# A change to a kernel

A Trainium2 kernel in raw Bass. Each change is traced through the code before it is run; then its result is given, and at the end why.

## The inputs

From the reference program:

~~~python
D_MODEL = 1024
BATCH = 1
SEQ = 256
DEPTH = 1
HEAD_DIM = 64
ATTN_GROUPS = ((128, 1), (512, 4), (2048, 16))
N_GROUPS = len(ATTN_GROUPS)
ATTN_HEADS_PER_GROUP = 4
ATTN_GROUP_WIDTH = ATTN_HEADS_PER_GROUP * HEAD_DIM
Q_BLOCK = 128
ROPE_THETA = 10000.0
RWKV_HEADS = 8
RWKV_WIDTH = RWKV_HEADS * HEAD_DIM
DECAY_LORA = 32
ICLR_LORA = 32
GATE_LORA = 96
RWKV_GN_EPS = 64e-5
D_FF = 4 * D_MODEL
PLE_DIM = 256
NORM_EPS = 1e-6
ATTN_QKV_COLS = 3 * N_GROUPS * ATTN_GROUP_WIDTH
RWKV_SPLITS = (RWKV_WIDTH, 2 * RWKV_WIDTH, 3 * RWKV_WIDTH,
               3 * RWKV_WIDTH + DECAY_LORA, 3 * RWKV_WIDTH + DECAY_LORA + ICLR_LORA)
RWKV_COLS = 3 * RWKV_WIDTH + DECAY_LORA + ICLR_LORA + GATE_LORA
GATE_COLS = 2 * D_MODEL
IN_COLS = ATTN_QKV_COLS + RWKV_COLS + GATE_COLS
SB_HEADS = 4
DSA_HEADS = 4
NSA_HEADS = 4
BRANCH_WIDTH = 4 * HEAD_DIM
IDX_HEADS = 4
IDX_DIM = 64
DSA_TOPK = 256
CMP_LEN = 32
CMP_STRIDE = 16
CMP_HIDDEN = 128
SEL_LEN = 64
SEL_TOPN = 16
WINDOW = 512
def setup_inputs(seed=0):
    out = dict(first_inputs(seed))
    for name, value in second_inputs(seed + 1).items():
        if name != "x":
            out[name + "_2"] = value
    return out
def setup_inputs(seed=0):
    import zlib
    import numpy as np
    out = dict(_drawn_inputs(seed))
    spreads = {}
    factors = {'rwkv_k_k': 6.16,
     'rwkv_k_a': 3.393,
     'rwkv_ln_w': 3.925,
     'rwkv_ln_b': 4.059,
     'mix_post_norm': 3.843,
     'ffn_pre_norm': 4.05,
     'ffn_post_norm': 4.598,
     'ple_post_norm': 4.829,
     'norm_mix_2': 3.307,
     'cmp_pos_k_2': 8.0,
     'cmp_w1_k_2': 3.588,
     'cmp_w2_k_2': 3.198,
     'cmp_pos_v_2': 6.583,
     'norm_mem_q_2': 8.0,
     'norm_mem_kv_2': 8.0,
     'norm_ffn_2': 2.813}
    for name, (base, spread) in spreads.items():
        noise = np.random.default_rng([zlib.crc32(name.encode()), seed]).standard_normal(out[name].shape)
        drawn = base * np.exp(spread * noise) if base else spread * noise
        out[name] = __import__('jax').numpy.asarray(drawn.astype(out[name].dtype))
    for name, factor in factors.items():
        out[name] = (out[name] * factor).astype(out[name].dtype)
    return out
~~~

## The kernel

This version passes the check below. Parts that the changes do not touch are left out, as marked.

~~~python
from contextlib import ExitStack
import itertools
import math
import numpy as np
import concourse.bass as bass
from concourse import mybir
F32 = mybir.dt.float32
F32R = mybir.dt.float32r
ALU = mybir.AluOpType
ACT = mybir.ActivationFunctionType
AX = mybir.AxisListType.X
NEG = -1e30
# ... lines 13 to 92 left out
class Count:
    def __init__(self, handle):
        self.handle, self.value, self.n = handle, {}, 0
    def up(self, *name, by=1):
        self.n += by
        assert self.value.setdefault(name, self.n) == self.n, (self.handle, name)
        return self.handle
    def land(self, *name):
        return self.up(*name, by=16)
    def at(self, *name):
        assert self.value[name] if Count.known else True, name
        return self, self.value.get(name, 0)
Count.known = False
class Waits:
    def __init__(self, e):
        self.e, self.past = e, {}
    def wait_ge(self, count, value):
        if self.past.get(count, 0) < value:
            self.past[count] = value
            self.e.wait_ge(count.handle, value)
class Blank:
    def then_inc(self, sem, by=1):
        return self
    def wait_ge(self, sem, value):
        return self
# ... lines 118 to 122 left out
class Turns:
    def __init__(self):
        self.log, self.new = [], None
# ... lines 126 to 139 left out
    def beside(self, main, side, lag):
        more = self.go("side", side)
        n = 0
        while self.go("main", main):
            n += 1
            if n > lag and more:
                more = self.go("side", side)
        while more:
            more = self.go("side", side)
# ... lines 149 to 204 left out
def program(nc, A, consts, vecs, pt, out):
    with ExitStack() as ctx:
# ... lines 207 to 211 left out
        PSUM = ctx.enter_context(nc.psum_tensor("psum", [128, 8, 512], F32))
        OR, OC = 0, 6 * 2048
# ... lines 214 to 217 left out
        P = OPE + 2048
# ... lines 219 to 223 left out
        for n, (off, size) in enumerate(PARTS):
            with ExitStack() as st:
                if off:
                    st.enter_context(nc.sbuf_tensor(f"before{n}", [128, off], F32))
# ... lines 228 to 237 left out
        def view3(off, a, b):
            return view(off, a * b).rearrange("p (a b) -> p a b", a=a)
        def rview(off, n):
            size, a, x = min((size, a, m) for m, (x, (a, size)) in enumerate(zip(parts_mem, PARTS)) if a <= off and off + n <= a + size)
            return parts_mem[x][:, off - a:off - a + n]
        def rview3(off, a, b):
            return rview(off, a * b).rearrange("p (a b) -> p a b", a=a)
# ... lines 245 to 308 left out
        mHi, mLo = rview3(P + 25600, 8, 256), rview3(P + 27648, 8, 256)
        H = view3(P + 7168, 2, 1024)
        XN = view3(P + 9216, 2, 1024)
        xr = view3(P + 23552, 2, 1024)
        x_d = A["x"][0].rearrange("(i p) d -> p i d", p=128)
        gain = {"ff": view(P, 1024), "pg": view(P + 1024, 1024), "in2": view(P + 2048, 1024), "fi": view(P + 28672, 1024)}
# ... lines 315 to 320 stand in the diff
        QA = view3(P + 20736, 4, 256)
        vt = view3(P + 21760, 2, 660)
        memK = view3(P + 25128, 2, 256)
        memV = view3(P + 25640, 2, 256)
# ... lines 325 to 354 left out
        hid2 = view3(P + 11776, 22, 256)
        sl = [view(P + 2048 + 256 * i, 256) for i in range(2)]
# ... lines 357 to 362 left out
        def rslot3(n, nk, width):
            return rview3(slot_at(n), nk, width) if nk * width == 2048 else \
                rview(slot_at(n), nk * width).rearrange("p (k n) -> p k n", k=nk)
# ... lines 366 to 370 left out
                  ([(1152, 256, 0)], [128, 128]), ([(1476, 256, 0)], [128, 128]),
                  (dup(1024, 0) + dup(1408, 128), [128, 128]), (dup(1860, 0) + dup(1988, 128), [128, 128]),
                  ([(1732, 128, 0)], [128])]
        plan_f = [([(256 * n, 256, 0)], [128, 128]) for n in range(16)]
# ... lines 375 to 384 stand in the diff
                nk, width, w = self.shapes[j]
                return self.hi[j % 2][:, 0:nk * width].rearrange("p (k n) -> p k n", k=nk)
        def features(plan, W):
            return [([(W, c0, w, 0, 8, d0, 256) for c0, w, d0 in ps], (8, 256, max(d0 + w for _, w, d0 in ps))) for ps, _ in plan]
# ... lines 389 to 395 left out
             ([(w_in, 2048, 256, 0, 8, 0, 256)], (8, 256, 256))] + features(plan_qk, w_in) + gate_slots
        V_AT, QK_AT, GATE_AT = 5, 8, {2: 14, 3: 16, 0: 18, 1: 20}
        slots_2 = features(plan_2[3:], w2in) + [([(w2in, c0, w, k, 4, d0, 464) for c0, w, d0 in VP], (4, 464, 464)) for k in (0, 4)] + \
            tokens(w2in, 2128, 6)
# ... lines 400 to 413 stand in the diff
              "pg": (A["w_ple_gate"][0], [P + 11776, P + 13824, P + 15872, P + 3072], gh, gl),
              "wo2": (A["w_out_2"][0], [P + 26152, P + 28200, P + 19968, P + 17920], m2Hi, m2Lo)}
        def order_1():
# ... lines 417 to 421 left out
        gain_in = {k: count("gain_" + k) for k in ("ff", "pg", "in2", "fi")}
# ... lines 423 to 427 left out
        split_act, split_dve, split_pool = count("split_act"), count("split_dve"), count("split_pool")
        main_pe, main_act, main_dve, main_pool = [count("main_" + n) for n in ("pe", "act", "dve", "pool")]
# ... lines 430 to 439 left out
        mem_pe, mem_act, mem_dve = [count("mem_" + n) for n in ("pe", "act", "dve")]
        init_dve, init_pool = count("init_dve"), count("init_pool")
        SLOT = {}
        def parted(tag, j, first):
            if first or ST[tag].whole:
                return split_dve.at(tag, j, 0 if first else 1)
            return split_pool.at(tag, j)
        def landed(*name):
            return slot_in[SLOT[name]].at(*name) if Count.known else (slot_in[0], 0)
        def held(*name):
            return SLOT.get(name, 0)
        def sync_program(e):
# ... lines 452 to 475 left out
            def down(tag, ring, at):
# ... lines 477 to 543 left out
        def tensor_program(e, turns):
# ... lines 545 to 547 left out
            def bank(b):
                for event in free[b]:
                    q.wait_ge(*event)
                return PSUM[:, b, :]
# ... lines 552 to 579 left out
            def seam(tag, i, at_once=False):
                yield
                if at_once:
                    for _ in turn(tag, i, XN):
                        pass
                    yield
                    yield
                else:
                    yield from turn(tag, i, XN)
# ... lines 589 to 594 left out
            def head(tag, banks, freed, late):
                slots, plan = HEAD[tag]
                for i in range(2):
                    for b in range(2):
                        q.wait_ge(*seam_dve.at(head_of[tag], i, b))
                    for n in range(slots):
# ... lines 601 to 604 left out
                        off = 0
# ... lines 606 to 613 left out
                        if i == 1:
                            late(n)
                            free[banks[n]] = freed(n)
            def feature_chunk(st, j, b, widths, freed, late):
                p = bank(b)
                hi, lo_ = st.hi3(j), rslot3(held(st.tag, j), *st.shape(j)[0:2])
                off = 0
                for h, m in enumerate(widths):
                    o, c = p[0:m, 256 * h:256 * h + 256], slice(off, off + m)
                    for k in range(8):
                        q.wait_ge(*parted(st.tag, j, k < 4))
                        for i in range(2):
                            q.wait_ge(*split_act.at(st.tag, "u", i))
                        mm(o, hi[:, k, c], st.uh[:, k, :], k == 0, False)
                        mm(o, lo_[:, k, c], st.uh[:, k, :], False, False)
                        if k == 5:
                            if h == 0:
                                late()
                            yield
                    for i in range(2):
                        q.wait_ge(*split_dve.at(st.tag, "u", i))
                    for k in range(8):
                        t = mm(o, hi[:, k, c], st.ul[:, k, :], False, k == 7)
                    off += 128 if m == 128 else m
                    if h + 1 == len(widths):
                        t.then_inc(main_pe.up(st.tag, j, 1), 1)
                    if h == 0:
# ... lines 641 to 646 stand in the diff
                for s in range(n):
                    j = j0 + s
                    hi, lo_ = st.hi3(j), rslot3(held(st.tag, j), *st.shape(j)[0:2])
                    for i in range(2):
                        a = slice(128 * i, 128 * i + 128)
                        if s == 0:
                            bank(banks[i])
                        for kk in range(nk):
                            k = nk * s + kk
                            q.wait_ge(*parted(st.tag, j, kk < nk // 2))
                            t = mm3(PSUM[:, banks[i], 0:w], (st.uh[:, k, a], st.ul[:, k, a]), (hi[:, kk, 0:w], lo_[:, kk, 0:w]),
                                    k == 0, k == 7)
                            if kk == nk - 1:
                                t.then_inc(main_pe.up(st.tag, j, i), 1)
# ... lines 661 to 664 left out
                        if s == n - 1:
                            free[banks[i]] = freed(i)
            def block(tag, i, banks):
                for n in range(4):
                    wn = held(tag, n)
                    hi, lo_ = rview(WO[tag][1][n], 2048), rview(slot_at(wn), 2048)
# ... lines 671 to 683 left out
                for n in range(4):
                    hi = rview(WO[tag][1][n], 2048)
# ... lines 686 to 727 left out
            def nothing(*_):
# ... lines 729 to 1019 left out
            def attention():
                for i in range(2):
                    for hh in range(2):
# ... lines 1023 to 1066 left out
                        q.wait_ge(*main_act.at("v", 1, 1))
# ... lines 1068 to 1077 left out
            def up(tag, key, K, l, wait, freed, ring=pg):
                for i in range(2):
                    for n in range(2):
                        b = next(ring)
                        p = bank(b)
                        wait(i)
                        for k in range(K):
                            q.wait_ge(*landed(*key(k // 2)))
                            t = mm(p, l[:, k, 128 * i:128 * i + 128],
                                   slot(held(*key(k // 2)))[:, 1024 * (k % 2) + 512 * n:1024 * (k % 2) + 512 * n + 512], k == 0, k == K - 1)
                        t.then_inc(up_pe.up(tag, i, n), 1)
                        free[b] = freed(i, n)
                        yield
# ... lines 1091 to 1106 left out
                turns.go("wo", first_rows)
            turns.beside(first_rows, turn_parts("wo1", 1, mt, up_dve.at("m", 1, 1)), 1)
            turns.beside(block("wo1", 1, (1, 3)), seam("ff", 0), 9)
            def ff_in(tag):
# ... lines 1111 to 1117 stand in the diff
            turns.beside(ff_in("ff"), seam("ff", 1, True), 4)
            down_first("dn1")
            turns.beside(down_second("dn1", lambda i, n: seam_dve.at("pg", i, "pt", n)), seam_gate(0), 3)
            turns.beside(block("pg", 0, (0, 2)), seam_gate(1), 8)
            turns.beside(block("pg", 1, (1, 3)), seam("in2", 0), 10)
            st2 = ST["st2"]
# ... lines 1124 to 1127 left out
            def read2(n):
                return [main_act.at("qa", n) if n < 2 else rope_act.at("in2", n)]
            turns.beside(head("in2", (0, 1, 2), read2, lambda n: rotate2(n - 1)), seam("in2", 1, True), 4)
            def main_b():
                for n in range(3, 8):
                    yield from feature_chunk(st2, n - 3, next(pg), plan_2[n][1], read2(n), lambda n=n: rotate2(n - 1))
                yield from token_range(st2, 5, 2, 464, lambda i: [main_act.at("vt2", i), main_dve.at("vt2", i)], lambda: rotate2(7))
            turns.alone(main_b())
            pa2 = itertools.cycle((2, 3, 4))
            def up2(b, ring):
# ... lines 1138 to 1140 left out
                return up(b, lambda k: ("up2", b), 2, oC[:, 2 * b:2 * b + 2, :], wait,
                          lambda i, n: [up_dve.at(b, i, n) if b == 0 else up_dve.at(b, i, n, "read")], ring)
# ... lines 1143 to 1148 left out
            def stick():
                bs = [next(pa2) for _ in range(3)]
                p0, p1 = [bank(b) for b in bs[:2]], bank(bs[2])
                q.wait_ge(*main_act.at("qa", 1))
# ... lines 1153 to 1193 left out
                for i in range(2):
                    q.wait_ge(*main_act.at("vt2", i))
# ... lines 1196 to 1230 left out
            def dsa(i):
# ... lines 1232 to 1243 left out
                q.wait_ge(*main_dve.at("vt2", 1))
# ... lines 1245 to 1277 left out
            def nsa(i):
# ... lines 1279 to 1305 left out
                for br in (1, 2):
# ... lines 1307 to 1310 left out
                    q.wait_ge(*main_dve.at("vt2", 1))
# ... lines 1312 to 1332 left out
            def product(name, b, rhs, events, freed):
# ... lines 1334 to 1345 left out
                t.then_inc(mem_pe.up(name), 1)
# ... lines 1347 to 1352 left out
            def mem_side(i):
# ... lines 1354 to 1358 left out
                for hh in range(2):
                    for par in range(2):
                        half = half_rows[par]
                        t = mm(PSUM[:, banks[par], 256 * hh:256 * hh + 256], mq[half, hh, 128 * i:128 * i + 128], memK[half, hh, :], True, True)
                        if hh == 1:
                            t.then_inc(mem_pe.up("s", i, par), 1)
                    free[banks[par]] = [mem_dve.at("s", i, 2 + par)]
                yield
                for j in range(2):
# ... lines 1368 to 1372 left out
                    t.then_inc(mem_pe.up("t", i, j), 1)
# ... lines 1374 to 1385 left out
                t.then_inc(mem_pe.up("o", i), 1)
# ... lines 1387 to 1397 left out
            t.then_inc(mem_pe.up("v"), 1)
            free[0], free[1] = [mem_act.at("v", 0)], [mem_act.at("v", 1)]
            turns.drive(*sides)
            def mem_out(i, banks):
# ... lines 1402 to 1409 left out
                t.then_inc(mem_pe.up("y", i), 1)
# ... lines 1411 to 1417 left out
        def scalar_program(e, turns):
            q = Waits(e)
            pa, pg = itertools.cycle((2, 3, 4)), itertools.cycle((0, 1))
            def bank(b):
                return PSUM[:, b, :]
            def act(o, a, f, bias=0.0, scale=1.0, accum=None):
                if accum is None:
                    return e.activation(o, a, f, bias=bias, scale=scale)
                return e.activation(o, a, f, bias=bias, scale=scale, accum_out=accum)
            def copy(o, a):
                return e.activation(o, a, ACT.Copy)
# ... lines 1429 to 1440 left out
            def split(st, j):
# ... lines 1442 to 1444 left out
                whole, hi = slot3(held(st.tag, j), nk, width), st.hi3(j)
# ... lines 1446 to 1448 left out
                for h in range(2):
                    r = slice(nk // 2 * h, nk // 2 * (h + 1))
                    copy(hi[:, r, 0:w], whole[:, r, 0:w]).then_inc(split_act.up(st.tag, j, h), 1)
            def split_u(st, i):
# ... lines 1453 to 1455 left out
                copy(st.uh[:, :, a], uT[:, :, a]).then_inc(split_act.up(st.tag, "u", i), 1)
            head_of = {"st1": "x", "ff": "ff", "st2": "in2", "fn": "fn"}
            def head(tag, st, read):
                slots, plan = HEAD[tag]
# ... lines 1460 to 1472 left out
            def feature_chunk(st, j, widths, read):
                split(st, j + 1)
                for _ in range(2 * len(widths) - 1):
                    yield
                if len(widths) == 1:
                    yield
                q.wait_ge(*main_pe.at(st.tag, j, 1))
                read()
                yield
            def token_range(st, j0, n, read):
                nk = 8 // n
                banks = [next(pg), next(pg)]
                for s in range(n):
                    split(st, j0 + s + 1)
                    for i in range(2):
                        for _ in range(nk // 2):
                            yield
                        if s == n - 1:
                            q.wait_ge(*main_pe.at(st.tag, j0 + s, i))
                            read(i, bank(banks[i]))
            def split_wo(tag, n, *events):
                whole, hi = slot(held(tag, n)), rview(WO[tag][1][n], 2048)
# ... lines 1495 to 1497 left out
                for h in range(2):
                    c = slice(1024 * h, 1024 * h + 1024)
                    copy(hi[:, c], whole[:, c]).then_inc(wo_act.up(tag, "hi", n, h), 1)
            def split_down(tag, k, hid_at, last):
# ... lines 1502 to 1508 left out
                copy(rview(base, 1024), slot(held(tag, k // 2))[:, 1024 * (k % 2):1024 * (k % 2) + 1024]).then_inc(down_act.up(tag, "wh", k), 1)
                q.wait_ge(*hid_at(k))
                copy(rview(base + 1024, 256), hid[:, k, :]).then_inc(down_act.up(tag, "ah", k), 1)
# ... lines 1512 to 1521 left out
            for i in range(2):
                for n in range(2):
                    q.wait_ge(*ple_pe.at(i, n))
                    copy(pE[:, i, 512 * n:512 * n + 512], bank(2 + (2 * i + n) % 3)).then_inc(ple_act.up(i, n), 1)
# ... lines 1526 to 1530 left out
            def z_read(s, b):
# ... lines 1532 to 1536 left out
                for n, (p, j, m) in enumerate(pieces):
                    z = halves(bank(b))[0:p, j:j + m, :]
                    copy(ZS[s % 2][0:p, j:j + m, 1:257], z).then_inc(z_act.up(s, n, "z"), 1)
# ... lines 1540 to 1547 left out
            def rope_read(tag, n, m, b, zs):
                if n >= (2 if tag == "qk" else 4):
                    q.wait_ge(*(rope_pe.at(tag, n - 2) if tag == "qk" else rope_pool.at(tag, n - 2)))
                copy(zs, halves(bank(b))[:, 0:m, :]).then_inc(rope_act.up(tag, n), 1)
            def qkv():
# ... lines 1553 to 1555 left out
                def read_v(r, w):
                    return lambda i, p: copy(vtok[:, i, 512 * r:512 * r + w], p[:, 0:w]).then_inc(main_act.up("v", r, i), 1)
# ... lines 1558 to 1562 left out
            def gate(r):
                def read(i, p):
                    act(gates_sb[:, i, 512 * r:512 * r + 512], p, ACT.Tanh, scale=0.5).then_inc(main_act.up("g1", r, i), 1)
# ... lines 1566 to 1570 left out
            def rwkv():
# ... lines 1572 to 1574 left out
                act(zm[0:96, 13, :], zm[0:96, 13, :], ACT.Sigmoid).then_inc(rw_act.up("sg"), 1)
# ... lines 1576 to 1584 left out
                for h in range(2):
                    p = bank(next(rw_bank))
                    q.wait_ge(*rw_pe.at("g", h))
                    copy(G4[:, 512 * h:512 * h + 512], p).then_inc(rw_act.up("g", h), 1)
# ... lines 1589 to 1615 left out
                for i in range(2):
                    p = bank(next(rw_bank))
                    q.wait_ge(*rw_pe.at("vt", i))
                    copy(VT[:, i, :], p).then_inc(rw_act.up("vt", i), 1)
# ... lines 1620 to 1623 left out
                def turned():
                    q.wait_ge(*z_dve.at(z_last(6)))
                    for n in range(2):
                        p = bank(next(rw_bank))
                        q.wait_ge(*rw_pe.at("bk", n))
                        copy(BK[:, n, :], p).then_inc(rw_act.up("bk", n), 1)
                        yield
                def normed(i, p):
# ... lines 1632 to 1635 left out
                    copy(Y, p).then_inc(rw_act.up("y", i), 1)
# ... lines 1637 to 1649 left out
                for i in range(2):
# ... lines 1651 to 1654 left out
                    def chain():
                        for lv in range(6):
# ... lines 1657 to 1660 left out
                            if lv < 5:
                                copy(XA, oA).then_inc(rw_act.up("x", i, lv, 0), 1)
                                q.wait_ge(*rw_pe.at("X", i, lv, 1))
                                copy(XB, oB).then_inc(rw_act.up("x", i, lv, 1), 1)
                            else:
                                upper, lower = half_rows
                                q.wait_ge(*rw_pe.at("X", i, lv, 1))
                                copy(XB[lower], oB[lower]).then_inc(rw_act.up("x", i, lv, 1), 1)
                                copy(XA[lower], oA[lower]).then_inc(rw_act.up("xa", i), 1)
                                copy(UA[upper], oA[upper]).then_inc(rw_act.up("x", i, lv, 0), 1)
# ... lines 1671 to 1675 left out
                        copy(XB[half_rows[0]], o[half_rows[0]]).then_inc(rw_act.up("x21", i), 1)
# ... lines 1677 to 1694 left out
            def attention():
                for i in range(2):
                    for hh in range(2):
# ... lines 1698 to 1706 left out
                        for par in range(2):
                            for b0 in range(0, nb, 4):
# ... lines 1709 to 1711 left out
                                copy(at_eT[par][:, 128 * b0:128 * (b0 + k)], p[:, 0:128 * k]).then_inc(at_act.up("t", i, hh, par, b0), 1)
# ... lines 1713 to 1716 left out
                        copy(o_attn[:, hh, 128 * i:128 * i + 128], p[:, 0:128]).then_inc(at_act.up("o", i, hh), 1)
# ... lines 1718 to 1743 left out
            def seam(tag, i, events, y, x_at=None):
                for event in events:
                    q.wait_ge(*event)
                if y is not None:
                    post_square(tag, i, y)
                q.wait_ge(*seam_dve.at(tag, i, "h"))
                square(tag, i, H[:, i, :], XN[:, i, :])
                for _ in range(3):
                    yield
# ... lines 1753 to 1756 left out
            turns.beside(block(), seam("ff", 0, [wo_pe.at("wo1", "y", 0)], [bank(0), bank(2)]), 9)
            def relu2(n, b):
                if n >= 2:
                    q.wait_ge(*main_dve.at("ff", n - 2))
                act(rl[n % 2], halves(bank(b)), ACT.Relu).then_inc(main_act.up("ff", n), 1)
            def swiglu(n, b):
# ... lines 1763 to 1769 stand in the diff
                for j in range(len(st.slots)):
# ... lines 1771 to 1777 stand in the diff
            def down_second():
                for _ in range(4):
                    yield
            def seam_gate(i):
                q.wait_ge(*down_pe.at("dn1", i, 31))
# ... lines 1783 to 1789 stand in the diff
            split_wo("pg", 1)
            turns.beside(down_second(), seam_gate(0), 3)
            split_wo("pg", 2)
            split_wo("pg", 3)
            turns.beside(block(), seam_gate(1), 8)
            def seam_ple(i, banks):
# ... lines 1796 to 1798 left out
                for n in range(2):
                    act(half_of(XN, i, n), bank(banks[n]), ACT.Sigmoid).then_inc(seam_act.up("in2", i, "sg", n), 1)
# ... lines 1801 to 1804 left out
                yield from seam("in2", i, [], None)
            turns.beside(block(), seam_ple(0, (0, 2)), 10)
            st2 = ST["st2"]
            def read2(n, b):
                if n < 2:
                    copy(QA[:, 2 * n:2 * n + 2, :], halves(bank(b))).then_inc(main_act.up("qa", n), 1)
# ... lines 1811 to 1814 left out
            def read_vt(i, p):
                copy(vt[:, i, 0:256], p[:, 0:256])
                act(g12[:, 12 * i:12 * i + 12], p[:, 448:460], ACT.Tanh, scale=0.5).then_inc(main_act.up("vt2", i), 1)
# ... lines 1818 to 1825 left out
            def gates_main():
                for r in range(6):
                    def read(i, p):
                        if r >= 2:
                            q.wait_ge(*cmp_pe.at("w1"))
                        act(half_of(gate2[r // 2], i, r % 2), p, ACT.Tanh, scale=0.5).then_inc(main_act.up("g2", r, i), 1)
# ... lines 1832 to 1837 left out
            def stick():
# ... lines 1839 to 1860 left out
                copy(oC[:, 0:2, :], halves(p)).then_inc(stick_act.up("o"), 1)
# ... lines 1862 to 1868 left out
            def turn4(done_a, done_p, name, eT, W, pool):
                for j in range(W // 128):
                    p = bank(next(pool))
                    q.wait_ge(*done_p.at(name, j))
                    copy(eT[:, 512 * j:512 * j + 512], p).then_inc(done_a.up(name, j), 1)
# ... lines 1874 to 1901 left out
            def nsa(i):
# ... lines 1903 to 1911 left out
                copy(eTc[0:15, :], p[0:15, :]).then_inc(nsa_act[i].up("ct"), 1)
# ... lines 1913 to 1940 left out
            def seam_add(tag, i):
                for n in range(2):
                    q.wait_ge(*seam_dve.at(tag, i, "add", n))
                square(tag, i, H[:, i, :], XN[:, i, :])
                for _ in range(3):
                    yield
            turns.beside(block(), seam_add("mq", 0), 9)
            def product(name, b, dst):
                for _ in range(3):
                    yield
                q.wait_ge(*mem_pe.at(name))
                copy(dst, halves(bank(b))).then_inc(mem_act.up(name), 1)
# ... lines 1953 to 1956 left out
            def mem_side(i):
# ... lines 1958 to 1965 left out
                for j in range(2):
                    p = bank(next(pm[i]))
                    q.wait_ge(*mem_pe.at("t", i, j))
                    copy(eT[:, 512 * j:512 * j + 512], p).then_inc(mem_act.up("t", i, j), 1)
                yield
                p = bank(next(pm[i]))
                q.wait_ge(*mem_pe.at("o", i))
                copy(oM[:, :, 128 * i:128 * i + 128], p[:, 0:256].rearrange("p (h t) -> p h t", h=2)).then_inc(mem_act.up("o", i), 1)
# ... lines 1974 to 1977 left out
            q.wait_ge(*mem_pe.at("v"))
            for i in range(2):
                copy(memV[:, i, :], bank(i)[:, 0:256]).then_inc(mem_act.up("v", i), 1)
# ... lines 1981 to 1987 stand in the diff
            turns.alone(down_second())
            q.wait_ge(*seam_dve.at("fi", 1, "add", 1))
            square("fi", 1, H[:, 1, :], XN[:, 1, :])
        def vector_program(e, turns):
            q = Waits(e)
            pa, pg = itertools.cycle((2, 3, 4)), itertools.cycle((0, 1))
            def bank(b):
                return PSUM[:, b, :]
            tt = e.tensor_tensor
            def ts(o, a, s1, s2, op0, op1):
                return e.tensor_scalar(o, a, s1, s2, op0, op1) if op1 is not None else e.tensor_scalar(o, a, s1, None, op0)
            def stt(o, a, s, b, op0, op1):
                return e.scalar_tensor_tensor(out=o, in0=a, scalar=s, in1=b, op0=op0, op1=op1)
# ... lines 2001 to 2006 left out
            def post_norm(tag, i, y, h, hsrc):
# ... lines 2008 to 2014 left out
                for n in range(2):
                    c = slice(512 * n, 512 * n + 512)
                    stt(XN[:, i, c], y[n], rs, gain[tag][:, c], ALU.mult, ALU.mult).then_inc(seam_dve.up(tag, i, "pt", n), 1)
# ... lines 2018 to 2035 left out
            def split(st, j):
# ... lines 2037 to 2040 left out
                for h in range(2 if st.whole else 1):
                    r = slice(nk // 2 * h, nk // 2 * (h + 1))
                    q.wait_ge(*split_act.at(st.tag, j, h))
                    tt(rslot3(n, nk, width)[:, r, 0:w], slot3(n, nk, width)[:, r, 0:w], st.hi3(j)[:, r, 0:w].bitcast(F32), ALU.subtract) \
                        .then_inc(split_dve.up(st.tag, j, h), 1)
            def split_u(st, tag, i):
                a = slice(128 * i, 128 * i + 128)
                q.wait_ge(*split_act.at(st.tag, "u", i))
                if st.ul is ulr:
                    q.wait_ge(*head_pe.at(tag, 0 if i == 0 else HEAD[tag][0] - 1))
                tt(st.ul[:, :, a], uT[:, :, a], st.uh[:, :, a].bitcast(F32), ALU.subtract).then_inc(split_dve.up(st.tag, "u", i), 1)
            def head(tag, st, read, late):
                slots, plan = HEAD[tag]
# ... lines 2054 to 2065 left out
            def feature_chunk(st, j, widths, read, late):
                split(st, j + 1)
                late()
                for _ in range(2 * len(widths) - 1):
                    yield
                if len(widths) == 1:
                    yield
                read()
                yield
# ... lines 2075 to 2086 left out
            def split_wo(tag, n):
                whole, hi, lo_ = slot(held(tag, n)), rview(WO[tag][1][n], 2048), rview(slot_at(held(tag, n)), 2048)
                for h in range(2 if tag != "pg" else 1):
                    c = slice(1024 * h, 1024 * h + 1024)
                    q.wait_ge(*wo_act.at(tag, "hi", n, h))
                    tt(lo_[:, c], whole[:, c], hi[:, c].bitcast(F32), ALU.subtract).then_inc(wo_dve.up(tag, "lo", n, h), 1)
            def split_down(tag, k):
# ... lines 2094 to 2097 left out
                tt(rview(OR + 2048 * n + 1024 * (k % 2), 1024)[:, 0:640], slot(n)[:, 1024 * (k % 2):1024 * (k % 2) + 640],
                   rview(base, 1024)[:, 0:640].bitcast(F32), ALU.subtract).then_inc(down_dve.up(tag, "wl", k), 1)
# ... lines 2100 to 2105 left out
            def nothing(*_):
# ... lines 2107 to 2150 left out
            def rwkv():
# ... lines 2152 to 2192 left out
                for c in range(4):
                    s = slice(256 * c, 256 * c + 256)
                    q.wait_ge(*z_dve.at(c))
                    stt(E4[:, s], zm[:, c, :], vec("rwkv_r_k", c), KM[:, s], ALU.mult, ALU.mult).then_inc(rw_dve.up("rk", c), 1)
# ... lines 2197 to 2211 left out
                for c in range(4):
                    stt(AR[:, c, :, 0, :], v42(KK)[:, c], -1.0, v42(Qx)[:, c], ALU.mult, ALU.mult).then_inc(rw_dve.up("ar", c), 1)
# ... lines 2214 to 2365 left out
            def up(tag, events, read, ring=pg):
                for i in range(2):
                    for n in range(2):
                        p = bank(next(ring))
                        q.wait_ge(*up_pe.at(tag, i, n))
                        for event in events:
                            q.wait_ge(*event)
                        read(i, n, p)
                        yield
            def read_r(i, n, p):
                stt(half_of(mt, i, n), half_of(gates_sb, i, 2 + n), 1.0, p, ALU.add, ALU.mult).then_inc(up_dve.up("r", i, n), 1)
            def read_a(i, n, p):
                x = tm[2 * i + n]
                stt(x, half_of(gates_sb, i, n), 1.0, p, ALU.add, ALU.mult).then_inc(up_dve.up("a", i, n), 1)
# ... lines 2380 to 2397 left out
            def seam(tag, i, banks):
                q.wait_ge(*xr_in.at("xr"))
                post_norm(tag, i, [bank(b) for b in banks], H, xr)
                norm(tag, i, H[:, i, :], XN[:, i, :])
                yield
                yield from turn(tag, i, "ffn_pre_norm", uT)
            first_rows = block()
            for _ in range(3):
                turns.go("wo", first_rows)
            turns.beside(first_rows, turn_parts("wo1", 1), 1)
            turns.beside(block(), seam("ff", 0, (0, 2)), 9)
# ... lines 2409 to 2421 stand in the diff
                for j in range(len(st.slots)):
# ... lines 2423 to 2429 stand in the diff
            def down_second():
                for _ in range(4):
                    yield
            def seam_gate(i):
# ... lines 2434 to 2440 stand in the diff
            turns.beside(down_second(), seam_gate(0), 3)
            split_wo("pg", 2)
            split_wo("pg", 3)
            turns.beside(block(), seam_gate(1), 8)
# ... lines 2445 to 2454 left out
            st2 = ST["st2"]
# ... lines 2456 to 2459 left out
            turns.beside(head("in2", st2, nothing, lambda n: rotate2(n - 1)), seam_ple(1), 4)
            def read_vt(i, p):
                q.wait_ge(*main_act.at("vt2", i))
                for d in range(2):
                    e.tensor_copy(vt[:, i, 256:640].rearrange("p (n d v) -> p n d v", n=3, d=2)[:, :, d, :],
                                  p[:, 256:448].rearrange("p (n v) -> p n v", n=3)).then_inc(main_dve.up("vt2", i, d), 1)
                ts(g12[:, 12 * i:12 * i + 12], g12[:, 12 * i:12 * i + 12], 0.5, 0.5, ALU.mult, ALU.add).then_inc(main_dve.up("vt2", i, "g"), 1)
                ts(wsc[:, 4 * i:4 * i + 4], p[:, 460:464], 0.0625, None, ALU.mult, None).then_inc(main_dve.up("vt2", i), 1)
# ... lines 2468 to 2474 left out
            def read_up2(b):
                def read(i, n, p):
                    m, g = half_of(mt2, i, n), half_of(gate2[b], i, n)
                    stt(g, g, 1.0, p, ALU.add, ALU.mult).then_inc(up_dve.up(b, i, n, *(["read"] if b else [])), 1)
                    if b:
                        q.wait_ge(*up_dve.at(b, i, n, "read"))
                        q.wait_ge(*up_dve.at(b - 1, i, n))
                        tt(m, m, g, ALU.add).then_inc(up_dve.up(b, i, n), 1)
# ... lines 2483 to 2492 left out
            def stick():
# ... lines 2494 to 2506 left out
                stt(SPL, Z, 0.0, TM, ALU.max, ALU.add).then_inc(stick_dve.up("sp"), 1)
# ... lines 2508 to 2539 left out
            def dsa(i):
# ... lines 2541 to 2548 left out
                for j in range(2):
                    q.wait_ge(*main_dve.at("vt2", j))
                src = msk
                for h in range(4):
                    if h:
                        q.wait_ge(*done.at("acc", h - 1))
                    stt(acc[:, 0:W], rel[:, h, 0:W], wsc[:, 4 * i + h:4 * i + h + 1], src, ALU.mult, ALU.add).then_inc(done.up("acc", h), 1)
# ... lines 2556 to 2581 left out
            def nsa_keys():
                yield
                yield
                for h in range(2):
# ... lines 2586 to 2595 left out
                    stt(x, y, 1.0, x, ALU.add, ALU.mult).then_inc(cmp_dve.up("h", h), 1)
# ... lines 2597 to 2605 left out
            def nsa(i):
# ... lines 2607 to 2630 left out
                q.wait_ge(*main_dve.at("vt2", i, "g"))
# ... lines 2632 to 2669 left out
            def seam_add(tag, i, event, banks, name):
                q.wait_ge(*event)
                for n in range(2):
                    tt(half_of(H, i, n), half_of(H, i, n), bank(banks[n]), ALU.add).then_inc(seam_dve.up(tag, i, "add", n), 1)
                norm(tag, i, H[:, i, :], XN[:, i, :])
                yield
                yield from turn(tag, i, name, uT)
# ... lines 2677 to 2683 left out
            def mem_side(i):
# ... lines 2685 to 2688 left out
                for h in range(4):
                    q.wait_ge(*mem_pe.at("s", i, h % 2))
# ... lines 2691 to 2706 left out
            turns.drive(*sides)
            def mem_out():
                for _ in range(2):
# ... lines 2710 to 2716 stand in the diff
                q.wait_ge(*down_pe.at("dn2", i, 21))
                for n in range(2):
                    tt(half_of(H, i, n), half_of(H, i, n), bank(banks[n]), ALU.add).then_inc(seam_dve.up("fi", i, "add", n), 1)
                q.wait_ge(*seam_act.at("fi", i, "ns"))
# ... lines 2721 to 2723 left out
                stt(XN[:, i, :], H[:, i, :], rs, gain["fi"], ALU.mult, ALU.mult).then_inc(seam_dve.up("fi", i, "y"), 1)
# ... lines 2725 to 2727 left out
        def gpsimd_program(e, turns):
# ... lines 2729 to 2734 left out
            def split(st, j):
                if j == len(st.slots) or st.whole:
                    return
                nk, width, w = st.shape(j)
                r, n = slice(nk // 2, nk), held(st.tag, j)
                q.wait_ge(*split_act.at(st.tag, j, 1))
                tt(rslot3(n, nk, width)[:, r, 0:w], slot3(n, nk, width)[:, r, 0:w], st.hi3(j)[:, r, 0:w].bitcast(F32), ALU.subtract) \
                    .then_inc(split_pool.up(st.tag, j), 1)
            def head(tag, st, read, late):
                slots, plan = HEAD[tag]
# ... lines 2745 to 2753 left out
            def feature_chunk(st, j, widths, read, late):
                split(st, j + 1)
                late()
                for _ in range(2 * len(widths) - 1):
                    yield
                if len(widths) == 1:
                    yield
                read()
                yield
# ... lines 2763 to 2771 left out
            def split_wo(tag, n):
                whole, hi, lo_ = slot(held(tag, n)), rview(WO[tag][1][n], 2048), rview(OR + 2048 * held(tag, n), 2048)
                q.wait_ge(*wo_act.at(tag, "hi", n, 1))
                tt(lo_[:, 1024:2048], whole[:, 1024:2048], hi[:, 1024:2048].bitcast(F32), ALU.subtract).then_inc(wo_pool.up(tag, "lo", n), 1)
# ... lines 2776 to 2792 left out
            def nothing(*_):
# ... lines 2794 to 2859 left out
            def seam(tag, i, post, more=3):
                if post:
                    root(tag, i, "pr", "pm", 2)
                root(tag, i, "nr", "nm", 4)
                yield from steps(3)
# ... lines 2865 to 2868 left out
            turns.beside(steps(11), seam("ff", 0, True), 9)
            def ff_in(tag, down):
                st = ST[tag]
                yield from head(tag, st, nothing, nothing)
                for j in range(len(st.slots)):
                    if j + 1 == len(st.slots):
                        for k in range(2):
                            split_down(down, k)
                    yield from feature_chunk(st, j, [128, 128], nothing, nothing)
# ... lines 2878 to 2943 left out
            turns.beside(steps(2), seam("fn", 0, False), 99)
# ... lines 2945 to 2957 left out
        for f, turns in zip((gpsimd_program, scalar_program, tensor_program, vector_program), logs):
            f(Blank(), turns)
        for turns in logs:
# ... lines 2961 to 3007 left out
~~~

## The check

Each version is built for the chip and then run in the instruction-level simulator with its race detector on. The run must end, and the outputs must be finite and agree with the reference within bounds. A version can fail by a data race, a semaphore race, a deadlock, NaN or inf, wrong values, a read of memory that it has not written, or a refusal by the build. The simulator fills memory that was never written with NaN and refuses most reads of bytes that still belong to an earlier tile. The race detector takes semaphore waits and drains, with what follows from them, as order. Queue order serves between TensorE's matmuls and transposes, except in the row-tile case below; on another engine it does not order a compute instruction's write after an earlier compute instruction's read, whatever the distance. It also counts as data races, when nothing orders them, two engines on one PSUM bank and 32-partition quadrant, reads included; two matmuls from different row tiles of one tiling mode into one bank and quadrant; and two Pool instructions in which different Q7 cores both read or both write the same 16 partitions, the cores being counted from each operand's start partition. A wait on an engine's compute instruction covers its earlier compute instructions. Most reads of SBUF or PSUM bytes last written under another tensor's name are refused, padding included.

## Change 1, to the kernel above

~~~diff
--- before.py
+++ after.py
@@ -315,6 +315,7 @@
         half_rows = [slice(0, 64), slice(64, 128)]
         hid1 = view3(P + 11776, 32, 256)
         rl = [view3(P + 512 * i, 2, 256) for i in range(2)]
+        rh = [view3(P + 30208 + 512 * i, 2, 256) for i in range(2)]
         gh, gl = rview3(P + 5120, 8, 256), rview3(OU, 8, 256)
         gate2 = [view3(P + 11776 + 2048 * b, 2, 1024) for b in range(3)]
         RC = view3(P + 17920, 11, 256)
@@ -375,10 +376,16 @@
         plan_n = [([(128 * n, 128, 0), (2816 + 128 * n, 128, 128)], [128, 128]) for n in range(22)]
         VP = [(512, 256, 0), (1088, 64, 256), (1924, 64, 320), (2052, 76, 384), (1472, 4, 460)]
         class Stream:
-            def __init__(self, tag, W, slots, shapes, uh, ul, hi):
+            def __init__(self, tag, W, slots, shapes, uh, ul, hi, both=None):
                 self.tag, self.W, self.slots, self.shapes = tag, W, slots, shapes
                 self.whole = tag in ("st1", "st2")
-                self.uh, self.ul, self.hi = uh, ul, hi
+                self.uh, self.ul, self.hi, self.both = uh, ul, hi, both
+                if both is not None:
+                    self.uh, self.ul = [both[:, n, :].rearrange("p (k n) -> p k n", k=8) for n in range(2)]
+            def wide(self, j):
+                return self.both is not None and j > 0
+            def u2(self, k):
+                return self.both[:, :, 256 * k:256 * k + 256]
             def shape(self, j):
                 return self.shapes[j]
             def hi3(self, j):
@@ -400,14 +407,16 @@
         slots_f = features(plan_f[3:], A["w_ff_in"][0])
         slots_n = features(plan_n[2:], A["w_ffn_in_2"][0])
         ulr = rview3(OU, 8, 256)
+        def pair(off):
+            return rview(off, 4096).rearrange("p (s n) -> p s n", s=2)
         ST = {"st1": Stream("st1", w_in, slots_1, [s for _, s in slots_1], rview3(OR + 2048 * 3, 8, 256), ulr,
                             [rview(OR + 2048 * 4, 2048), rview(OR + 2048 * 1, 2048)]),
               "st2": Stream("st2", w2in, slots_2, [s for _, s in slots_2], rview3(OR + 2048 * 2, 8, 256), ulr,
                             [rview(OR + 2048 * 4, 2048), rview(OR + 2048 * 1, 2048)]),
-              "ff": Stream("ff", None, slots_f, [s for _, s in slots_f], rview3(P + 19968, 8, 256), rview3(P + 22016, 8, 256),
-                           [rview(P + 24064, 2048), rview(P + 26112, 2048)]),
-              "fn": Stream("fn", None, slots_n, [s for _, s in slots_n], rview3(P + 17408, 8, 256), rview3(P + 19456, 8, 256),
-                           [rview(P + 21504, 2048), rview(P + 23552, 2048)])}
+              "ff": Stream("ff", None, slots_f, [s for _, s in slots_f], None, None,
+                           [rview(P + 24064, 2048), rview(P + 26112, 2048)], pair(P + 19968)),
+              "fn": Stream("fn", None, slots_n, [s for _, s in slots_n], None, None,
+                           [rview(P + 21504, 2048), rview(P + 23552, 2048)], pair(P + 17408))}
         HEAD = {"z": (2, plan_z), "ff": (3, plan_f), "in2": (3, plan_2), "fn": (2, plan_n)}
         DOWN = {"dn1": (A["w_ff_out"][0], hid1, 32, P + 3072, P + 19968), "dn2": (A["w_ffn_out_2"][0], hid2, 22, P + 3072, P + 17408)}
         WO = {"wo1": (A["w_out"][0], [P + 15360 + 2048 * n for n in range(4)], mHi, mLo),
@@ -641,6 +650,27 @@
                         yield
                 free[b] = freed
                 yield
+            def wide_chunk(st, j, b, freed):
+                hi, lo_ = st.hi3(j), rslot3(held(st.tag, j), *st.shape(j)[0:2])
+                for i in range(2):
+                    q.wait_ge(*split_dve.at(st.tag, "u", i))
+                for h in range(2):
+                    p, c = bank(b + h), slice(128 * h, 128 * h + 128)
+                    for k in range(8):
+                        q.wait_ge(*parted(st.tag, j, k < 4))
+                        if k < 7:
+                            mm(p, hi[:, k, c], st.u2(k), k == 0, False)
+                        mm(p[:, 0:256], lo_[:, k, c], st.uh[:, k, :], False, False)
+                        if k == 7:
+                            t = mm(p, hi[:, k, c], st.u2(k), False, True)
+                        if k == 3:
+                            yield
+                    if h == 1:
+                        t.then_inc(main_pe.up(st.tag, j, 1), 1)
+                    if h == 0:
+                        yield
+                free[b] = free[b + 1] = freed
+                yield
             def token_range(st, j0, n, w, freed, late):
                 nk = 8 // n
                 banks = [next(pg), next(pg)]
@@ -1111,7 +1141,10 @@
                 yield from head(tag, (0, 1, 2), lambda n: [main_dve.at(tag, n)], nothing)
                 n = HEAD[tag][0]
                 for j in range(len(ST[tag].slots)):
-                    yield from feature_chunk(ST[tag], j, (n + j) % 4, [128, 128], [main_dve.at(tag, n + j)], nothing)
+                    if ST[tag].wide(j):
+                        yield from wide_chunk(ST[tag], j, 2 - 2 * (j % 2), [main_dve.at(tag, n + j, "x")])
+                    else:
+                        yield from feature_chunk(ST[tag], j, (n + j) % 4, [128, 128], [main_dve.at(tag, n + j)], nothing)
             def seam_gate(i):
                 yield
                 yield from turn_parts("pg", i, H, seam_dve.at("pg", i, "h"))
@@ -1763,7 +1796,16 @@
                 if n >= 2:
                     q.wait_ge(*main_dve.at("fn", n - 2))
                 act(sl[n % 2], bank(b)[:, 0:256], ACT.Sigmoid).then_inc(main_act.up("fn", n), 1)
-            def ff_in(tag, read, down, hid_at):
+            def low_sum(tag, n, b):
+                if n >= HEAD[tag][0] + 3:
+                    q.wait_ge(*main_dve.at(tag, n - 2, "x"))
+                copy(rh[n % 2], PSUM[:, b:b + 2, 256:512]).then_inc(main_act.up(tag, n, "x"), 1)
+            def swiglu_wide(n, b):
+                low_sum("fn", n, b)
+                q.wait_ge(*main_dve.at("fn", n - 2))
+                q.wait_ge(*main_dve.at("fn", n, "x"))
+                act(sl[n % 2], rl[n % 2][:, 0, :], ACT.Sigmoid).then_inc(main_act.up("fn", n), 1)
+            def ff_in(tag, read, wide, down, hid_at):
                 st = ST[tag]
                 yield from head(tag, st, lambda n: read(n, n))
                 n = HEAD[tag][0]
@@ -1771,7 +1813,8 @@
                     if j + 1 == len(st.slots):
                         for k in range(2):
                             split_down(down, k, hid_at, None)
-                    yield from feature_chunk(st, j, [128, 128], lambda: read(n + j, (n + j) % 4))
+                    yield from feature_chunk(st, j, [128, 128], lambda: wide(n + j, 2 - 2 * (j % 2)) if st.wide(j) else
+                                             read(n + j, (n + j) % 4))
             def down_first(tag, hid_at, last):
                 for k in range(2, DOWN[tag][2]):
                     split_down(tag, k, hid_at, last)
@@ -1783,7 +1826,7 @@
                 post_square("pg", i, [bank(b) for b in ((0, 2), (1, 3))[i]])
                 yield
                 yield from turn_parts("pg", i)
-            turns.beside(ff_in("ff", relu2, "dn1", lambda k: main_dve.at("ff", k // 2)),
+            turns.beside(ff_in("ff", relu2, lambda n, b: low_sum("ff", n, b), "dn1", lambda k: main_dve.at("ff", k // 2)),
                          seam("ff", 1, [wo_pe.at("wo1", "y", 1)], [bank(1), bank(3)]), 4)
             down_first("dn1", lambda k: main_dve.at("ff", k // 2), main_pe.at("ff", 12, 1))
             split_wo("pg", 0, down_pe.at("dn1", 0, 31))
@@ -1981,7 +2024,7 @@
             turns.drive(*sides)
             turns.alone(three())
             turns.beside(three(), seam_add("fn", 0), 99)
-            turns.beside(ff_in("fn", swiglu, "dn2", lambda k: main_dve.at("fn", k)), seam_add("fn", 1), 2)
+            turns.beside(ff_in("fn", swiglu, swiglu_wide, "dn2", lambda k: main_dve.at("fn", k)), seam_add("fn", 1), 2)
             down_first("dn2", lambda k: main_dve.at("fn", k), main_pe.at("fn", 19, 1))
             q.wait_ge(*seam_dve.at("fi", 0, "add", 1))
             square("fi", 0, H[:, 0, :], XN[:, 0, :])
@@ -2409,13 +2452,32 @@
             def relu2(n, b):
                 q.wait_ge(*main_act.at("ff", n))
                 tt(hid1[:, 2 * n:2 * n + 2, :], halves(bank(b)), rl[n % 2], ALU.mult).then_inc(main_dve.up("ff", n), 1)
+            def sums(tag, n, b):
+                if n >= 2:
+                    q.wait_ge(*main_dve.at(tag, n - 2))
+                q.wait_ge(*main_act.at(tag, n, "x"))
+                tt(rl[n % 2], PSUM[:, b:b + 2, 0:256], rh[n % 2], ALU.add).then_inc(main_dve.up(tag, n, "x"), 1)
+            def relu2_wide(n, b):
+                sums("ff", n, b)
+                q.wait_ge(*main_dve.at("ff", n, "x"))
+                stt(hid1[:, 2 * n:2 * n + 2, :], rl[n % 2], 0.0, rl[n % 2], ALU.max, ALU.mult).then_inc(main_dve.up("ff", n), 1)
+            def swiglu_wide(n, b):
+                if n < 22:
+                    sums("fn", n, b)
+                if n - 1 > HEAD["fn"][0]:
+                    m = n - 1
+                    s, x = sl[m % 2], rl[m % 2]
+                    q.wait_ge(*main_act.at("fn", m))
+                    tt(s, s, x[:, 0, :], ALU.mult).then_inc(main_dve.up("fn", m, "a"), 1)
+                    q.wait_ge(*main_dve.at("fn", m, "a"))
+                    tt(hid2[:, m, :], s, x[:, 1, :], ALU.mult).then_inc(main_dve.up("fn", m), 1)
             def swiglu(n, b):
                 p, s = bank(b), sl[n % 2]
                 q.wait_ge(*main_act.at("fn", n))
                 tt(s, s, p[:, 0:256], ALU.mult).then_inc(main_dve.up("fn", n, "a"), 1)
                 q.wait_ge(*main_dve.at("fn", n, "a"))
                 tt(hid2[:, n, :], s, p[:, 256:512], ALU.mult).then_inc(main_dve.up("fn", n), 1)
-            def ff_in(tag, read, down):
+            def ff_in(tag, read, wide, down):
                 st = ST[tag]
                 yield from head(tag, st, lambda n: read(n, n), nothing)
                 n = HEAD[tag][0]
@@ -2423,7 +2485,8 @@
                     if j + 1 == len(st.slots):
                         for k in range(2):
                             split_down(down, k)
-                    yield from feature_chunk(st, j, [128, 128], lambda: read(n + j, (n + j) % 4), nothing)
+                    yield from feature_chunk(st, j, [128, 128], lambda: wide(n + j, 2 - 2 * (j % 2)) if st.wide(j) else
+                                             read(n + j, (n + j) % 4), nothing)
             def down_first(tag):
                 for k in range(2, DOWN[tag][2]):
                     split_down(tag, k)
@@ -2434,7 +2497,7 @@
                 post_norm("pg", i, [bank(b) for b in ((0, 2), (1, 3))[i]], H, H)
                 yield
                 yield from turn_parts("pg", i)
-            turns.beside(ff_in("ff", relu2, "dn1"), seam("ff", 1, (1, 3)), 4)
+            turns.beside(ff_in("ff", relu2, relu2_wide, "dn1"), seam("ff", 1, (1, 3)), 4)
             down_first("dn1")
             split_wo("pg", 0)
             split_wo("pg", 1)
@@ -2710,7 +2773,8 @@
                     yield
             turns.alone(mem_out())
             turns.beside(mem_out(), seam_add("fn", 0, mem_pe.at("y", 0), (0, 2), "norm_ffn_2"), 99)
-            turns.beside(ff_in("fn", swiglu, "dn2"), seam_add("fn", 1, mem_pe.at("y", 1), (1, 3), "norm_ffn_2"), 2)
+            turns.beside(ff_in("fn", swiglu, swiglu_wide, "dn2"), seam_add("fn", 1, mem_pe.at("y", 1), (1, 3), "norm_ffn_2"), 2)
+            swiglu_wide(22, 0)
             down_first("dn2")
             def final(i, banks):
                 ss, rs = norm_ss["fi", i][:, 3:4], norm_ss["fi", i][:, 4:5]
~~~

### Trace

1. Hunks in order.
   - `rh`: two [128,2,256] scratch tiles at P+30208 and P+30720, ending at P+31232.
   - `Stream`: `both`, `wide(j)`, `u2(k)`; `uh`/`ul` become halves of one 4096-word range, with `pair` at P+19968 (ff) and P+17408 (fn).
   - TensorE: `wide_chunk` on banks b and b+1; `ff_in` picks it for j > 0.
   - ScalarE: `low_sum`, `swiglu_wide`, new names `(tag, n, "x")` in `main_act`; `ff_in` takes `wide`; both calls change.
   - VectorE: `sums`, `relu2_wide`, `swiglu_wide`, new `"x"` names in `main_dve`; calls change, and `swiglu_wide(22, 0)` follows the fn `beside`.

2. Layout of `both`. `pair(P + 19968)` split by s gives s=0 at 19968 and s=1 at 22016, exactly the old `uh` and `ul`. For fn, 17408 and 19456 match as well. Does `rview` find one part holding 4096 words? `PARTS` is left out. The ranges already served (17408–19456, 17920–19968, 19456–21504, 19968–22016, 21504–23552, 22016–24064) overlap in a chain, so disjoint parts would need one part over all of them. The lookup also permits overlapping parts, so this is likely rather than proven. Writers and readers of `uh` and `ul` all go through the same slices, so the tensor name agrees.

3. The arithmetic in `wide_chunk`. `u2(k)` is [128,2,256]: columns 0:256 carry uh, 256:512 carry ul. `mm(p, hi[:, k, c], st.u2(k), k == 0, False)` puts hi·uh in the first half and hi·ul in the second; `lo_` adds lo·uh to 0:256. The sum of halves is the old three-product result. The k=0 start clears the bank's written bits and sets all 512 columns, before the first `lo_` matmul. At k=7, lo comes first and the full-width hi is last. The output is 512 fp32, one bank, which the PSUM page of the Trainium skill allows. Output 2-D against moving 3-D holds equal element counts; the `mm` helper is unseen, and this is a small build risk.

4. Operand waits on TensorE. `split_dve.at(st.tag, "u", i)` is awaited for both i, and `split_u` on VectorE itself waits for `split_act` "u", so uh is covered transitively. The hi rows 0–3 are covered through `split_dve`, rows 4–7 through `split_pool`, each of which waits for the matching `split_act`. Signals: only h=1 increments `main_pe (tag, j, 1)`, which a consumer reads after both banks, since the wait covers earlier TensorE work.

5. Banks, ff: head n=0,1,2 in banks 0,1,2; j=0 in bank 3. j=1 gives b=0 (banks 0,1; free on `main_dve` ff 0 and 1). j=2 gives b=2 (banks 2,3; free on ff 2 and 3). j=3 returns to 0,1 on `(ff, 4, "x")`; j=12 uses 2,3. Banks, fn: head in 0,1; j=0 in bank 2; j=1 in 0,1; j=2 in 2,3; j=19 in 0,1. The `bank(b + h)` call waits each bank's own event, bank 3's earlier user in fn included; that setting of `free` is left out.
   Does "x" release too early? VectorE's `sums` reads 0:256 of both banks after `q.wait_ge(*main_act.at(tag, n, "x"))`, so the ScalarE read of 256:512 is already complete. The two engines never read the pair together, and one "x" closes both reads.

6. `rh` reuse. ff n=4 writes `rh[0]`, n=5 `rh[1]`, n=6 waits `(ff, 4, "x")`. fn n=3 writes `rh[1]`, n=4 `rh[0]`, n=5 waits `(fn, 3, "x")`. The threshold `HEAD[tag][0] + 3` is 6 and 5, naming only existing events.
   `rh[0]` overlaps the wo2 hi tile P+28200..30248 by 40 words. VectorE and TensorE read that tile before fn; TensorE awaits the lo splits for its block, and ScalarE's copy follows a later `main_pe` wait, so the order follows. `gain["fi"]` ends at P+29696. Other tenants of P+30248..31232, and the SBUF end, are in left-out lines.

7. `rl` in ff. n=4 writes `rl[0]` on VectorE; its last writer was ScalarE `relu2` n=2, which VectorE awaited, and its last reader was VectorE's own n=2, awaited by `main_dve.at(tag, n - 2)`. Then `q.wait_ge(*main_dve.at("ff", n, "x"))` guards the read-after-write that the VectorE page says queue order does not guard. `stt` gives max(x,0)·x, the squared ReLU; hid1 rows 2n and 2n+1 match banks b and b+1. One PSUM input in `sums`, none in `stt`: legal.

8. `rl` and `sl` in fn, by hand.
   - n=3: VectorE `sums` into `rl[1]`; `2 > 2` is false, so nothing else, as narrow `swiglu` finished n=2. ScalarE waits (fn,1), then x3, then the sigmoid into `sl[1]`.
   - n=4: `sums` waits (fn,2); then m=3 waits `main_act` (fn,3), multiplies, waits "a", writes `hid2[:,3]` and raises (fn,3).
   - n=5: `sums` waits (fn,3) before overwriting `rl[1]`. Could ScalarE's sigmoid of n=3 still be reading it? VectorE awaited `main_act` (fn,3) in the previous call, so no.
   - n=21: sums 21 and finishes 20. `swiglu_wide(22, 0)` skips `sums` and finishes 21.

   Earlier contents of P..P+1024 in this phase are in left-out lines; ScalarE and TensorE uses are ordered by the waits, a Pool or DMA use cannot be seen.

9. Is there a cycle? ScalarE at n waits (fn,n−2), raised by VectorE's call for n−1, then x(n), which needs only ScalarE's earlier copy. VectorE's call for n waits act x(n), then `main_act` (fn,n−1), already issued earlier. ScalarE's `down_first` needs hid 21; VectorE raises it before its own `down_first`, hence no loop. The pair of `split_down` before the last chunk needs only hid 0 and 1 (fn) or n=0 (ff). A split of j+1 precedes the read of j on both engines.

10. Names and yields. `main_act` ("ff", n) no longer exists for n ≥ 4; the printed reader, `relu2`, now runs only for n ≤ 3. `main_pe` ff 12 and fn 19 still exist for `last`. `wide_chunk` yields at k=3 twice, once after h=0 and once at the end: four, equal to the three plus one in the other engines' `feature_chunk`.

11. Weighing. No printed line shows a fault. The riskiest new access is the two-bank read by ScalarE then VectorE before TensorE refills the pair; it is closed by the `main_act` "x" wait inside `sums` and `free[b] = free[b + 1] = freed`. What remains is unseen: tenants of the `rh` and `rl` bytes, the part lookup, and the 3-D moving operand. The forecast is a pass.

Verdict before the run: it passes the check (chance of passing: 79 in 100).

### Result

The version passed the check. It also gave the right result on a Trainium2 chip.

## Why change 1 passed

A near version read memory that it had not written, or went out of bounds:

~~~text
RuntimeError: Attempt to read data for sbuf tensor parts13 (id: 32) accessed memory that's potentially conflicting with
  - parts12 (line 228, 
~~~

From that version to this one:

~~~diff
--- before.py
+++ after.py
@@ -381,4 +381,6 @@
                 self.whole = tag in ("st1", "st2")
                 self.uh, self.ul, self.hi, self.both = uh, ul, hi, both
+                if both is not None:
+                    self.uh, self.ul = [both[:, n, :].rearrange("p (k n) -> p k n", k=8) for n in range(2)]
             def wide(self, j):
                 return self.both is not None and j > 0
@@ -412,7 +414,7 @@
               "st2": Stream("st2", w2in, slots_2, [s for _, s in slots_2], rview3(OR + 2048 * 2, 8, 256), ulr,
                             [rview(OR + 2048 * 4, 2048), rview(OR + 2048 * 1, 2048)]),
-              "ff": Stream("ff", None, slots_f, [s for _, s in slots_f], rview3(P + 19968, 8, 256), rview3(P + 22016, 8, 256),
+              "ff": Stream("ff", None, slots_f, [s for _, s in slots_f], None, None,
                            [rview(P + 24064, 2048), rview(P + 26112, 2048)], pair(P + 19968)),
-              "fn": Stream("fn", None, slots_n, [s for _, s in slots_n], rview3(P + 17408, 8, 256), rview3(P + 19456, 8, 256),
+              "fn": Stream("fn", None, slots_n, [s for _, s in slots_n], None, None,
                            [rview(P + 21504, 2048), rview(P + 23552, 2048)], pair(P + 17408))}
         HEAD = {"z": (2, plan_z), "ff": (3, plan_f), "in2": (3, plan_2), "fn": (2, plan_n)}
~~~

The easiest place to break was the pair of views over the same bytes. `rview` takes the smallest part that holds the requested range, so `rview(off, 4096)` may resolve to another named tensor than a 2048-word request at the same address.

The near version built `uh` and `ul` with `rview3(P + 19968, 8, 256)` and `rview3(P + 22016, 8, 256)`, while `both` came from `pair(P + 19968)`. `split_u` writes `st.uh` and `st.ul`; `wide_chunk` reads `st.u2(k)`, a slice of `both`. The addresses agree and the names need not.

The message reports a read of `parts13` that conflicts with `parts12`. Likely `parts13` is the part behind `both` and `parts12` the one written by the splits; the message does not name the views.

This version derives both halves from the pair: `self.uh, self.ul = [both[:, n, :].rearrange(...) for n in range(2)]`. Writer and reader then share one tensor. The deciding rule comes from the check: most reads of bytes last written under another tensor's name are refused. The bank pairs hold too: `sums` waits for ScalarE's `"x"` before reading, and TensorE refills after VectorE's `"x"`.

The trace in hindsight. Step 2 decided it: "Writers and readers of `uh` and `ul` all go through the same slices". Step 9 is false in two small places. "(fn,n−2), raised by VectorE's call for n−1" fails at n=3 and n=4: (fn,1) and (fn,2) are raised by narrow calls 1 and 2. "needs only ScalarE's earlier copy" omits the `main_dve.at(tag, n - 2)` wait in `sums`. Neither makes a cycle. Step 11 ranked the two-bank read above the name risk that the near version hit. The parts lookup, the tenants of `rh` and `rl`, and the moving operand through `mm` rested on left-out lines; the simulator pass settles them for the check. The message's two names over conflicting memory support the overlapping parts that step 2 left open; what it held likely, one part over the 4096 words, is borne out by the pass.

To carry over. When a change adds a wider view over bytes that narrower views already write, check which named tensor each lookup returns, since equal addresses do not make equal names; deriving the narrow views from the wide one settles it.
